# A change to a kernel

A Trainium2 kernel in raw Bass. Each change is traced through the code before it is run; then its result is given, and at the end why.

## The inputs

From the reference program:

~~~python
D_MODEL = 1024
BATCH = 1
SEQ = 512
DEPTH = 1
CHUNK = 64
Q_BLOCK = 128
PLE_DIM = 256
D_MIX = D_MODEL
D_ATTN = D_MIX // 2
D_CONV = D_MIX - D_ATTN
N_HEADS_A = 4
HEAD_DIM_V = D_ATTN // N_HEADS_A
HEAD_DIM_QK = HEAD_DIM_V // 2
CONV_WIDTH = 3
N_IN_PARTS = 8
D_IN = 4 * D_ATTN + 4 * D_CONV
EPS = 1e-6
SUBLN_EPS = 1e-5
DEPTH_2 = 2
N_MIXERS = 2
FOURIER_GROUPS = 4
FOURIER_GROUP_DIM = D_MODEL // FOURIER_GROUPS
RET_HEADS = 4
RET_QK_DIM = D_MODEL // RET_HEADS
RET_V_DIM = 2 * RET_QK_DIM
RET_CHUNK = 128
ROPE_BASE = 10000.0
D_FF = -(-8 * D_MODEL // (3 * 256)) * 256
_drawn_inputs = setup_inputs
def setup_inputs(seed=0):
    out = dict(first_inputs(seed))
    for name, value in second_inputs(seed + 1).items():
        if name != "x":
            out[name + "_2"] = value
    return out
def setup_inputs(seed=0):
    import zlib
    import numpy as np
    out = dict(_drawn_inputs(seed))
    spreads = {}
    factors = {'lambda_k1': 4.164,
     'lambda_q2': 4.39,
     'subln_gain': 6.354,
     'post_norm_gain': 4.275,
     'ple_norm_gain': 7.597,
     'b_ada_2': 5.312,
     'norm_mix_g_2': 44.333,
     'norm_ffn_g_2': 8.0,
     'final_norm_g_2': 8.049,
     'b_ada_final_2': 4.289}
    for name, (base, spread) in spreads.items():
        noise = np.random.default_rng([zlib.crc32(name.encode()), seed]).standard_normal(out[name].shape)
        drawn = base * np.exp(spread * noise) if base else spread * noise
        out[name] = __import__('jax').numpy.asarray(drawn.astype(out[name].dtype))
    for name, factor in factors.items():
        out[name] = (out[name] * factor).astype(out[name].dtype)
    return out
~~~

## The kernel

This version passes the check below. Parts that the changes do not touch are left out, as marked.

~~~python
import concourse.bass as bass
from concourse import mybir
from contextlib import ExitStack
P = 128
S = 512
D = 1024
KD = D // P
# ... lines 8 to 13 stand in the diff
LAM_INIT = 0.2
N_ADA = 14
ADA_RING = 2
ADA_LAG = 6
COL = {}
NCOL = 0
for _name, _n in (("pre", KD), ("post", KD), ("ple", KD), ("final", KD), ("subln", 1), ("conv", 3 * NH),
                  ("c", KD), ("b_ada", N_ADA * KD), ("mix", 2 * KD), ("ffn", 2 * KD), ("lam", 4 * 64),
                  ("slope", NH), ("ident", P)):
    COL[_name] = NCOL
    NCOL += _n
# ... lines 25 to 34 left out
CH = {}
_c = 0
for _name, _n in (("body", 8 * NH), ("out", 8), ("ple", 2), ("gate", 8), ("dft1", 1), ("dft2", 4), ("fout", 8),
                  ("up0a", 24), ("down0a", 12), ("up0b", 20), ("down0b", 10),
                  ("ret", 12), ("retbody", 16 * (NH - 1)), ("retout", 4),
                  ("up1a", 24), ("down1a", 12), ("up1b", 20), ("down1b", 10)):
    CH[_name] = _c
    _c += _n
# ... lines 43 to 49 stand in the diff
    TI[_name] = _c
    _c += _n
AUX = {}
_c = 0
for _name, _n in (("pre", 1), ("body", 7 * NH), ("post", 1), ("ada4", 1), ("ple", 1), ("four", 1), ("ada5", 1),
                  ("ada6", 1), ("ffn0", 1), ("ada7", 1), ("ada", 6), ("rnorm", 1),
                  ("ret", 2 * NH), ("ffn1", 1), ("final", 1)):
    AUX[_name] = _c
    _c += _n
# ... lines 59 to 69 left out
def build(nc, W, ADA, XT, PT, COLS, DIST, ROPE, DECAY, OUT):
# ... lines 71 to 73 left out
    with ctx:
        def sb(name, shape, dt=fp32):
            return ctx.enter_context(nc.sbuf_tensor(name, shape, dt))
        def sem(name):
            return ctx.enter_context(nc.semaphore(name))
        w_raw = sb("w_raw", [P, RING, 1024])
        w_hi = sb("w_hi", [P, RING, 1024], f32r)
        w_lo = sb("w_lo", [P, RING, 1024], f32r)
# ... lines 82 to 84 left out
        a_hi = sb("a_hi", [P, KD, S], f32r)
        a_lo = sb("a_lo", [P, KD, S], f32r)
        b_hi = sb("b_hi", [P, 12, S], f32r)
        b_lo = sb("b_lo", [P, 12, S], f32r)
# ... lines 89 to 94 left out
        small = sb("small", [P, 64])
        mod = sb("mod", [P, N_ADA * KD])
        gs = sb("gs", [P, 5 * KD])
        scr = sb("scr", [P, 9216])
        banks = ctx.enter_context(nc.psum_tensor("banks", [P, 8, 512], fp32))
        aux = banks[:, 7, :]
        ident = cols[:, COL["ident"]:COL["ident"] + P]
        zero, eps6, eps5, neglam, gsub = (small[:, n:n + 1] for n in range(5))
        lamv = small[:, 6:8]
        mx, nmx, rsum, rrec, c1 = (small[:, n:n + 2] for n in (8, 10, 12, 14, 16))
        lamp = small[:, 18:20]
# ... lines 106 to 112 stand in the diff
        Q, K, VB, ZA, dist, bias = (area(n) for n in range(6))
        SC = area(6, 4).rearrange("p (u m) s -> p u m s", m=2)
        WT = area(10, 2)
        CG = area(12)
        G = scr[:, 13 * S:14 * S + 2]
        lamt = scr[:, 15 * S:15 * S + 256]
        MIX, E = area(0, 8), area(8, 8)
        PV = scr[:, 16 * S:18 * S]
        GT = [tmp[:, 0, :], tmp[:, 1, :], area(16), area(17)]
        XG = {"pre": area(6, 8), "four": area(0, 8), "ffn0": area(10, 8), "rnorm": area(10, 8), "ffn1": area(10, 8)}
        KQ = ada_raw[:, :, :].rearrange("p a (b s) -> p (a b) s", s=S)
# ... lines 124 to 129 stand in the diff
        RT = area(12, 4)
        raw_in = [sem(f"raw_in{s}") for s in range(RING)]
        whi = sem("whi")
        wlo = sem("wlo")
        w_used = sem("w_used")
        ada_in = [sem(f"ada_in{s}") for s in range(ADA_RING)]
        ada_sum = sem("ada_sum")
        x_in = [sem(f"x_in{m}") for m in range(KD)]
        cols_in, p_in, dist_in, rope_in, dec_in = (
            sem(n) for n in ("cols_in", "p_in", "dist_in", "rope_in", "dec_in"))
        const = sem("const")
        link_s = sem("dve_link")
        tile_ready = sem("tile_ready")
        bank_read = [sem(f"bank_read{b}") for b in range(4)]
        aux_ready, aux_free = sem("aux_ready"), sem("aux_free")
        sq_ready, sq_added, r_ready = sem("sq_ready"), sem("sq_added"), sem("r_ready")
        xg_s = sem("xg_s")
        h_ready, h_hi, a_ready = sem("h_ready"), sem("h_hi"), sem("a_ready")
        lam_in, lam_e = sem("lam_in"), sem("lam_e")
        za_t, sc_ready, sc_read, nm_ready, ex_ready, w_ready = (
            sem(n) for n in ("za_t", "sc_ready", "sc_read", "nm_ready", "ex_ready", "w_ready"))
        v_hi, wt_hi, pv_ready, o_copied, o_sq, o_r, o_out, mix_hi, mix_ready = (
            sem(n) for n in ("v_hi", "wt_hi", "pv_ready", "o_copied", "o_sq", "o_r", "o_out", "mix_hi",
                             "mix_ready"))
        zc_t, cv_out = sem("zc_t"), sem("cv_out")
# ... lines 155 to 161 stand in the diff
            sem(n) for n in ("rot", "rot_hi", "rot_ready", "vv_hi", "gg_t", "pd", "pd_hi", "y_sum",
                             "y_cen", "y_sq", "y_qs", "y_r", "y_f", "y_hi", "y_ready"))
        out_done = sem("out_done")
        block = ctx.enter_context(nc.Block())
        NORMS = dict(pre=0, post=1, ple=2, four=3, ffn0=4, rnorm=5, ffn1=6, final=7)
        APPLY = dict(pre=0, four=1, ffn0=2, rnorm=3, ffn1=4)
        def col(name, n=0, k=1):
            return cols[:, COL[name] + n:COL[name] + n + k]
        def wait_tile(eng, at, t):
            eng.wait_ge(tile_ready, at("tile", t + 1))
        def read_out(ins, t):
            ins.then_inc(bank_read[t % 4], 1)
        def wait_read(eng, at, t):
            eng.wait_ge(bank_read[t % 4], at("bank", t // 4 + 1))
        flat = At()
        @block.sync
        def _(sp):
            def load_w(at, c, first=False):
                if not first:
                    sp.wait_ge(wlo, at("chunk", c - RING + 1))
                src = W[c] if at.i is None else W[bass.ds(at("chunk", c), 1), :, :].rearrange("a p n -> (a p) n")
                sp.dma_start(w_raw[:, c % RING, :], src).then_inc(raw_in[c % RING], 16)
            def load_ada(at, a, first=False):
                if not first:
                    sp.wait_ge(ada_sum, at("ada", a - ADA_RING + 1))
                src = ADA[a] if at.i is None else ADA[bass.ds(at("ada", a), 1), :, :].rearrange("a p n -> (a p) n")
                sp.dma_start(ada_raw[:, a % ADA_RING, :], src).then_inc(ada_in[a % ADA_RING], 16)
# ... lines 189 to 214 left out
        def _(pool):
            def lo_part(at, c, first=False):
                pool.wait_ge(whi, at("chunk", c + 1))
                pool.tensor_tensor(w_lo[:, c % RING, :], w_raw[:, c % RING, :],
                                   w_hi[:, c % RING, :].bitcast(fp32), ALU.subtract).then_inc(wlo, 1)
# ... lines 220 to 227 left out
        def _(act):
            act.dma_start(cols[:, :], COLS).then_inc(cols_in, 16)
            act.dma_start(dist, DIST).then_inc(dist_in, 16)
            def split_w(at, c, first=False):
                if c >= N_CHUNK:
                    return
                act.wait_ge(raw_in[c % RING], at("slot", 16 * (c // RING + 1)))
                if not first:
                    act.wait_ge(w_used, at("chunk", c - RING + 1))
                act.activation(w_hi[:, c % RING, :], w_raw[:, c % RING, :], ACT.Copy).then_inc(whi, 1)
            def square(at, v, m, src):
                if m >= 3:
                    act.wait_ge(sq_added, 6 * v + m - 2)
                dst = sqsum[:, :] if m == 0 else sq[:, m % 2, :]
                act.activation(dst, src, ACT.Square).then_inc(sq_ready, 1)
            def rsqrt(u, n, eps, done, at=flat):
                act.preload_act_table_set("natural_log_exp_and_others")
                act.wait_ge(aux_ready, at("aux", u + 1))
                act.activation(rinv[:, :], aux, ACT.Ln, bias=eps, scale=1.0 / n).then_inc(aux_free, 1)
                act.wait_ge(aux_free, at("aux", u + 1))
                act.activation(rinv[:, :], rinv[:, :], ACT.Exp, scale=-0.5).then_inc(done, 1)
            def norm_hi(v, shift, c=None, first_chunks=False, after=None):
                for m in range(KD):
# ... lines 251 to 255 left out
                    act.activation(a_hi[:, m, :], tmp[:, m % 2, :], ACT.Identity, bias=shift(m)).then_inc(h_hi, 1)
# ... lines 257 to 268 left out
            act.activation(ctanh, col("c", 0, KD), ACT.Tanh, scale=0.5).then_inc(lam_e, 1)
            act.wait_ge(lam_in, 1)
            act.activation(lamv, lamp, ACT.Exp).then_inc(lam_e, 1)
            t0, c0 = TI["body"], CH["body"]
# ... lines 273 to 278 left out
            def weights_hi(at, b):
                n = (b + 1) * P
                act.wait_ge(aux_ready, at("aux", AUX["body"] + 1 + b + 1))
                act.activation(b_hi[:, 9 + b % 2, 0:n], aux[:, 0:n], ACT.Copy).then_inc(wt_hi, 1)
            with act.Fori(0, NH) as i:
# ... lines 284 to 291 left out
                act.activation(tmp[:, 1, :], banks[:, 3, :], ACT.Tanh, scale=0.5).then_inc(za_t, 1)
                exps(at, 1)
                act.wait_ge(aux_ready, at("aux", AUX["body"] + 1))
                act.activation(b_hi[:, 8, :], aux, ACT.Copy).then_inc(v_hi, 1)
# ... lines 296 to 309 left out
                act.activation(tmp[:, 1, :], banks[:, 3, :], ACT.Tanh, scale=0.5).then_inc(zc_t, 1)
                act.wait_ge(pv_ready, at("one", 1))
                act.activation(sq[:, 0, :], banks[:, 4, :], ACT.Copy).then_inc(o_copied, 1)
                act.activation(sqsum[:, :], banks[:, 4, :], ACT.Square).then_inc(o_sq, 1)
                act.wait_ge(cv_out, at("one", 1))
                act.activation(b_hi[:, bass.ds(i + 4, 1), :].rearrange("p a s -> p (a s)"), tmp[:, 0, :], ACT.Copy,
                               scale=0.5).then_inc(mix_hi, 1)
# ... lines 317 to 319 left out
                act.activation(b_hi[:, bass.ds(i, 1), :].rearrange("p a s -> p (a s)"), tmp[:, 0, :],
                               ACT.Copy).then_inc(mix_hi, 1)
            act.dma_start(PV, PT).then_inc(p_in, 16)
            act.wait_ge(p_in, 16)
            act.activation(b_hi[:, 8:10, :].rearrange("p k s -> p (k s)"), PV, ACT.Copy).then_inc(p_hi, 1)
            c0, t0 = CH["out"], TI["out"]
# ... lines 326 to 343 left out
            for m in range(2, KD):
# ... lines 345 to 349 left out
                if m >= 3:
                    act.wait_ge(x_new, m - 2)
                    act.activation(a_hi[:, m - 3, :], X[:, m - 3, :], ACT.Copy).then_inc(xg_hi, 1)
            for m in range(5, KD):
                act.wait_ge(x_new, m + 1)
                act.activation(a_hi[:, m, :], X[:, m, :], ACT.Copy).then_inc(xg_hi, 1)
            c0, t0 = CH["gate"], TI["gate"]
# ... lines 357 to 368 left out
            for n in range(8):
                if n not in (3, 7):
                    split_w(flat, c0 + n + 4)
                if n == 1:
                    rsqrt(AUX["ple"], D, eps6, r_ready)
                if n >= 3:
                    for m in ((0, 1, 2, 3) if n == 3 else (n,)):
                        gate_tile(m)
                        if n == 3 and m == 0:
                            split_w(flat, c0 + n + 4)
                        if m:
                            gate_square(m - 1)
            gate_square(7)
# ... lines 382 to 403 stand in the diff
                if n < 7:
                    split_w(flat, c0 + n + 4)
                if n >= 3:
                    residual_squares(4, t0, (0, 1, 2, 3) if n == 3 else (n,))
            def up_body(at, c, t, j):
                for n in range(2):
                    split_w(at, c + 2 * n + 4)
                    wait_tile(act, at, t + 2 * n)
                    act.activation(T2[:, n, :], banks[:, (t + 2 * n) % 4, :], ACT.Tanh, scale=0.5).then_inc(hid_t, 1)
                    split_w(at, c + 2 * n + 5)
                    act.wait_ge(hid_f, at("hid", j + n + 1))
                    if at.i is None:
                        dst = b_hi[:, j % FT % HALF[0] + n, :]
                    else:
                        dst = b_hi[:, bass.ds(at("hid", j % FT % HALF[0] + n), 1), :].rearrange("p a s -> p (a s)")
                    act.activation(dst, HD[:, n, :], ACT.Copy, scale=0.5).then_inc(hid_hi, 1)
# ... lines 420 to 442 left out
            act.dma_start(scr[:, 8 * S:10 * S], ROPE).then_inc(rope_in, 16)
            rsqrt(AUX["rnorm"], D, eps6, r_ready)
            norm_hi(3, vector(6), CH["ret"] + 3)
            def keys_queries(at, c, t):
# ... lines 447 to 452 left out
                for n in range(4):
                    act.wait_ge(rot, at("four", n + 1))
                    act.activation(b_hi[:, n, :], RT[:, 1 + 2 * (n % 2), :], ACT.Copy).then_inc(rot_hi, 1)
            def head(at, c, t):
                for n in range(3):
                    split_w(at, c + n + 4)
                for n in range(4):
                    wait_tile(act, at, t + n)
                    act.activation(b_hi[:, 4 + n, :], banks[:, (t + n) % 4, :], ACT.Copy).then_inc(vv_hi, 1)
                split_w(at, c + 3 + 4)
                c, t = c + 4, t + 4
                for n in range(3):
# ... lines 465 to 467 left out
                    act.activation(RT[:, n, :], banks[:, (t + n) % 4, :], ACT.Tanh, scale=0.5).then_inc(gg_t, 1)
                for n in range(4):
                    act.wait_ge(pd, at("four", n + 1))
                    act.activation(b_hi[:, 8 + n, :], tmp[:, n % 2, :], ACT.Copy).then_inc(pd_hi, 1)
# ... lines 472 to 474 left out
                act.activation(RT[:, 3, :], banks[:, t % 4, :], ACT.Tanh, scale=0.5).then_inc(gg_t, 1)
            def group_norm(at, c, early):
# ... lines 477 to 485 left out
                for n in range(4):
                    act.wait_ge(y_f, at("four", n + 1))
                    act.activation(b_hi[:, 8 + n, :], Y[:, n, :], ACT.Copy, scale=0.5).then_inc(y_hi, 1)
# ... lines 489 to 494 left out
            c0, t0 = CH["retbody"], TI["retbody"]
# ... lines 496 to 504 left out
            c0, t0 = CH["retout"], TI["retout"]
# ... lines 506 to 514 left out
        def _(dve):
            linked = [0]
            def link(ins, at=flat):
                linked[0] += 1
                ins.then_inc(link_s, 1)
                dve.wait_ge(link_s, at("link", linked[0]))
            steps = [0]
            def ada(at=flat, k=1):
                for _ in range(k):
                    a = steps[0]
                    steps[0] += 1
                    f = a % KD
                    dve.wait_ge(ada_in[a % ADA_RING], at("adaslot", 16 * (a // ADA_RING + 1)))
                    src = ada_raw[:, a % ADA_RING, :]
                    if f == 0:
                        ins = dve.tensor_scalar(ada_acc[:, :], src, cact[:, 0:1], None, ALU.mult)
                    else:
                        dve.wait_ge(ada_sum, at("ada", a))
                        ins = dve.scalar_tensor_tensor(out=ada_acc[:, :], in0=src, scalar=cact[:, f:f + 1],
                                                       in1=ada_acc[:, :], op0=ALU.mult, op1=ALU.add)
                    ins.then_inc(ada_sum, 1)
            def ada_out(u, g, at=flat):
                dve.wait_ge(aux_ready, at("aux", u + 1))
                if at.i is None:
                    dst, b = mod[:, KD * g:KD * g + KD], col("b_ada", KD * g, KD)
                else:
                    dst = mod[:, bass.ds(at("eight", KD * g), KD)]
                    b = cols[:, bass.ds(at("eight", COL["b_ada"] + KD * g), KD)]
                dve.tensor_tensor(dst, aux[:, 0:KD], b, ALU.add).then_inc(aux_free, 1)
            def add_square(v, m):
# ... lines 545 to 549 left out
                dve.tensor_tensor(sqsum[:, :], sqsum[:, :], sq[:, m % 2, :], ALU.add).then_inc(sq_added, 1)
            def gained(name, m, g):
                dve.tensor_scalar(XG[name][:, m, :], X[:, m, :], g(m), None, ALU.mult).then_inc(xg_s, 1)
            def norm_apply(name, a, shift, after=None):
                dve.wait_ge(r_ready, NORMS[name] + 1)
                dve.wait_ge(xg_s, 8 * a + 8)
                def lo(m):
                    dve.wait_ge(h_hi, 8 * a + m + 1)
                    dve.scalar_tensor_tensor(out=a_lo[:, m, :], in0=tmp[:, m % 2, :], scalar=shift(m),
                                             in1=a_hi[:, m, :].bitcast(fp32), op0=ALU.add,
                                             op1=ALU.subtract).then_inc(a_ready, 1)
# ... lines 561 to 585 left out
                        add_square(v, m - 1)
                        if name:
                            wait_read(dve, flat, t0 + m - 1)
                            gained(name, m - 1, gain(a))
                    if m == KD - 1 and name:
                        wait_read(dve, flat, t0 + m)
                        gained(name, m, gain(a))
            dve.memset(zero, 0.0)
# ... lines 594 to 599 stand in the diff
                gained("pre", m, lambda m: col("pre", m))
                add_square(0, m)
            norm_apply("pre", 0, lambda m: zero)
            lt = lamt.rearrange("p (a n) -> p a n", a=4)
            lc = col("lam", 0, 256).rearrange("p (a n) -> p a n", a=4)
            link(dve.tensor_tensor(lt[:, 0:2, :], lc[:, 0:2, :], lc[:, 2:4, :], ALU.mult))
            dve.tensor_reduce(lamp, lt[:, 0:2, :], AX.X, ALU.add).then_inc(lam_in, 1)
            dve.wait_ge(lam_e, 1)
            link(dve.tensor_scalar(ctanh, ctanh, 1.0, 0.5, ALU.add, ALU.mult))
            link(dve.tensor_tensor(cact, ctanh, col("c", 0, KD), ALU.mult))
# ... lines 610 to 613 left out
            link(dve.tensor_scalar(gple, col("ple", 0, KD), 0.5, None, ALU.mult))
# ... lines 615 to 618 left out
            def softmax_a(at, b):
                n = (b + 1) * P
                dve.wait_ge(sc_ready, at("unit", b + 1))
                for m in range(2):
                    dve.scalar_tensor_tensor(out=SC[:, b % 2, m, 0:n], in0=banks[:, 5 + m, 0:n], scalar=0.125,
                                             in1=bias[:, 3 * P - P * b:S], op0=ALU.mult,
                                             op1=ALU.add).then_inc(sc_read, 1)
# ... lines 626 to 628 left out
            def softmax_b(at, b):
# ... lines 630 to 636 left out
                dve.scalar_tensor_tensor(out=WT[:, b % 2, 0:n], in0=SC[:, b % 2, 1, 0:n], scalar=c1[:, 0:1],
                                         in1=WT[:, b % 2, 0:n], op0=ALU.mult, op1=ALU.add).then_inc(w_ready, 1)
            def weights_lo(at, b):
                n = (b + 1) * P
                dve.wait_ge(wt_hi, at("unit", b + 1))
                dve.tensor_tensor(b_lo[:, 9 + b % 2, 0:n], aux[:, 0:n], b_hi[:, 9 + b % 2, 0:n].bitcast(fp32),
                                  ALU.subtract).then_inc(aux_free, 1)
            base = linked[0]
            per_link = 1 + 4 * 4 + 4 + 1
            with dve.Fori(0, NH) as i:
                at = At(i, chunk=8, tile=8, bank=2, aux=7, unit=4, one=1, two=2, eight=8, link=per_link,
                        ada=8, adaslot=64)
# ... lines 649 to 659 left out
                dve.tensor_tensor(b_lo[:, 8, :], aux, b_hi[:, 8, :].bitcast(fp32), ALU.subtract).then_inc(aux_free, 1)
# ... lines 661 to 689 left out
                dve.scalar_tensor_tensor(out=b_lo[:, bass.ds(i + 4, 1), :].rearrange("p a s -> p (a s)"),
                                         in0=tmp[:, 0, :], scalar=0.5,
                                         in1=b_hi[:, bass.ds(i + 4, 1), :].rearrange("p a s -> p (a s)").bitcast(fp32),
                                         op0=ALU.mult, op1=ALU.subtract).then_inc(mix_ready, 1)
# ... lines 694 to 702 left out
                dve.tensor_tensor(b_lo[:, bass.ds(i, 1), :].rearrange("p a s -> p (a s)"), tmp[:, 0, :],
                                  b_hi[:, bass.ds(i, 1), :].rearrange("p a s -> p (a s)").bitcast(fp32),
                                  ALU.subtract).then_inc(mix_ready, 1)
# ... lines 706 to 711 left out
            dve.tensor_tensor(b_lo[:, 8:10, :].rearrange("p k s -> p (k s)"), PV,
                              b_hi[:, 8:10, :].rearrange("p k s -> p (k s)").bitcast(fp32),
                              ALU.subtract).then_inc(p_ready, 1)
# ... lines 715 to 722 left out
            t1 = TI["ple"]
            def xg_lo(m):
                dve.wait_ge(xg_hi, m + 1)
                dve.tensor_tensor(a_lo[:, m, :], X[:, m, :], a_hi[:, m, :].bitcast(fp32),
                                  ALU.subtract).then_inc(xg_ready, 1)
            dve.wait_ge(r_ready, 2)
            for m in range(KD):
# ... lines 730 to 733 left out
                dve.scalar_tensor_tensor(out=X[:, m, :], in0=tmp[:, m % 2, :], scalar=col("post", m), in1=X[:, m, :],
                                         op0=ALU.mult, op1=ALU.add).then_inc(x_new, 1)
# ... lines 736 to 746 left out
            dve.wait_ge(aux_free, AUX["body"] + 7 * NH)
            scale_columns(1, col("mix", 0, KD), 1)
            for m in range(4, KD):
                wait_read(dve, flat, t1 + m)
# ... lines 751 to 753 left out
            for n in range(8):
                ada()
                if n >= 3:
                    for m in ((0, 1, 2, 3) if n == 3 else (n,)):
                        wait_read(dve, flat, t0 + m)
                        dve.wait_ge(e_ready, m + 1)
                        link(dve.scalar_tensor_tensor(out=E[:, m, :], in0=GT[m % 4], scalar=1.0,
                                                      in1=E[:, m, :], op0=ALU.add, op1=ALU.mult))
                        dve.tensor_tensor(X[:, m, :], X[:, m, :], E[:, m, :], ALU.add).then_inc(x_new, 1)
                        if m:
                            add_square(3, m - 1)
                            gained("four", m - 1, gain(1))
            dve.wait_ge(x_new, 2 * KD)
# ... lines 767 to 785 stand in the diff
                ada()
                if n >= 3:
                    if n == 3:
                        dve.wait_ge(aux_free, AUX["ada5"] + 1)
                        scale_columns(2, col("ffn", 0, KD), 4)
                    residuals(t0, (0, 1, 2, 3) if n == 3 else (n,), 2, 4, "ffn0", 2)
            def up_body(at, t, j):
                for n in range(2):
                    dve.wait_ge(hid_t, at("hid", j + n + 1))
                    g, u = (t + 2 * n) % 4, (t + 2 * n + 1) % 4
                    read_out(dve.scalar_tensor_tensor(out=SG[:, n, :], in0=T2[:, n, :], scalar=1.0,
# ... lines 797 to 802 left out
                    if at.i is None:
                        hi, lo = b_hi[:, k, :], b_lo[:, k, :]
                    else:
                        hi, lo = (b[:, bass.ds(at("hid", k), 1), :].rearrange("p a s -> p (a s)") for b in (b_hi, b_lo))
                    read_out(dve.scalar_tensor_tensor(out=lo, in0=HD[:, n, :], scalar=0.5, in1=hi.bitcast(fp32),
                                                      op0=ALU.mult, op1=ALU.subtract), u)
            def swiglu(layer, v, a_in, with_ada):
                g0 = 6 * layer
                norm_apply(f"ffn{layer}", a_in, vector(g0 + 3))
                for part, n_hid in zip("ab", HALF):
# ... lines 813 to 833 left out
                    elif layer == 0:
                        dve.wait_ge(aux_free, AUX["ada"] + 6)
# ... lines 836 to 842 left out
            def rotate(at, t):
                def rot_lo(n):
                    dve.wait_ge(rot_hi, at("four", n + 1))
                    dve.tensor_tensor(b_lo[:, n, :], RT[:, 1 + 2 * (n % 2), :], b_hi[:, n, :].bitcast(fp32),
                                      ALU.subtract).then_inc(rot_ready, 1)
                for n in range(2):
# ... lines 849 to 857 left out
                    dve.tensor_tensor(RT[:, 1, :], RT[:, 0, :], RT[:, 1, :], ALU.subtract).then_inc(rot, 1)
# ... lines 859 to 864 left out
                    dve.tensor_tensor(RT[:, 3, :], RT[:, 2, :], RT[:, 3, :], ALU.add).then_inc(rot, 1)
                rot_lo(2)
                rot_lo(3)
            def gate(at, n, tt):
# ... lines 869 to 897 left out
            def group_norm(at, t):
                for n in range(4):
# ... lines 900 to 906 left out
                    elif n == 3:
                        dve.tensor_tensor(sqsum[:, :], sqsum[:, :], Y[:, 3, :], ALU.add).then_inc(y_sum, 1)
# ... lines 909 to 911 left out
                for n in range(4):
                    dve.tensor_tensor(Y[:, n, :], Y[:, n, :], rinv[:, :], ALU.subtract).then_inc(y_cen, 1)
                for n in range(1, 4):
# ... lines 915 to 917 left out
                    dve.tensor_tensor(sqsum[:, :], sqsum[:, :], sq[:, n % 2, :], ALU.add).then_inc(y_qs, 1)
# ... lines 919 to 926 left out
                for n in range(4):
                    dve.wait_ge(y_hi, at("four", n + 1))
                    dve.scalar_tensor_tensor(out=b_lo[:, 8 + n, :], in0=Y[:, n, :], scalar=0.5,
                                             in1=b_hi[:, 8 + n, :].bitcast(fp32), op0=ALU.mult,
                                             op1=ALU.subtract).then_inc(y_ready, 1)
# ... lines 932 to 954 left out
            for m in range(KD):
                link(dve.tensor_tensor(tmp[:, m % 2, :], X[:, m, :], rinv[:, :], ALU.mult))
                dve.tensor_scalar(X[:, m, :], tmp[:, m % 2, :], gs[:, m:m + 1], mod[:, 12 * KD + m:12 * KD + m + 1],
                                  ALU.mult, ALU.add).then_inc(x_done, 1)
        @block.tensor
        def _(pe):
            pos = [0, 0]
            def chunk_begins(at, width):
                c, q = pos
                slot = c % RING
                begins = q == 0
                if begins:
                    pe.wait_ge(wlo, at("chunk", c + 1))
# ... lines 968 to 972 left out
            def mul(at, bank, x_hi, x_lo, first, last, done=False):
                begins, hi, lo = chunk_begins(at, P)
                out = banks[:, bank, :]
                mm = pe.matmul(out, lo, x_hi, start=first, stop=False)
                if begins:
                    mm.then_inc(w_used, 1)
                pe.matmul(out, hi, x_lo, start=False, stop=False)
                mm = pe.matmul(out, hi, x_hi, start=False, stop=last)
                if done:
                    mm.then_inc(tile_ready, 1)
            def wait_bank(at, t):
                if t >= 4:
                    pe.wait_ge(bank_read[t % 4], at("bank", t // 4))
            def gemm(at, t0, M, ks, rhs, ready=None, first_outer=True, hook=None):
                seen, opened = set(), set()
                order = gemm_order(len(ks), M, ks, first_outer)
                n_of = {}
                for n, (k, m) in enumerate(order):
                    if ready and k not in seen:
                        seen.add(k)
                        ready(k)
                    if m not in opened:
                        opened.add(m)
                        wait_bank(at, t0 + m)
                        n_of[m] = 0
                    hi, lo = rhs(k)
                    n_of[m] += 1
                    mul(at, (t0 + m) % 4, hi, lo, n_of[m] == 1, n_of[m] == len(ks), n_of[m] == len(ks))
                    if hook:
                        hook(n)
# ... lines 1003 to 1017 left out
            def ada_reduce(at, u, g):
                pe.wait_ge(ada_sum, at("ada", KD * (g + 1)))
                pe.wait_ge(aux_free, at("aux", u))
                for f in range(KD):
                    mm = pe.matmul(aux[:, f:f + 1], ada_acc[:, f * P:(f + 1) * P], ones[:, 0:1], start=True, stop=True)
                mm.then_inc(aux_ready, 1)
# ... lines 1024 to 1026 left out
            def scores(at, b):
# ... lines 1028 to 1033 left out
                for m in range(2):
                    p = slice(64 * m, 64 * m + 64)
                    mm = pe.matmul(banks[:, 5 + m, 0:n], Q[p, b * P:(b + 1) * P], K[p, 0:n], start=True, stop=True)
                mm.then_inc(sc_ready, 1)
            def transpose_v(at):
                wait_read(pe, at, t0 + 2)
                pe.wait_ge(aux_free, at("aux", A0))
                for s in range(TB):
                    mm = pe.transpose(aux[:, s * P:(s + 1) * P], VB[:, s * P:(s + 1) * P], ident)
                mm.then_inc(aux_ready, 1)
            def transpose_w(at, b):
                pe.wait_ge(w_ready, at("unit", b + 1))
                pe.wait_ge(aux_free, at("aux", A0 + 1 + b))
                for s in range(b + 1):
                    mm = pe.transpose(aux[:, s * P:(s + 1) * P], WT[:, b % 2, s * P:(s + 1) * P], ident)
                mm.then_inc(aux_ready, 1)
            def values(at, b):
                pe.wait_ge(aux_free, at("aux", A0 + 2 + b))
                out = banks[:, 4, b * P:(b + 1) * P]
                for s in range(b + 1):
# ... lines 1054 to 1058 left out
                    mm = pe.matmul(out, v1, w1, start=False, stop=(s == b))
                if b == TB - 1:
                    mm.then_inc(pv_ready, 1)
# ... lines 1062 to 1090 left out
            gemm(flat, t0, 4, range(KD), rhs_a, lambda k: pe.wait_ge(a_ready, k + 1))
            scores(flat, 0)
            with pe.Fori(0, NH - 1) as i:
                at = At(i, **per)
                body_rest(at)
                for n in range(8, 12):
                    body_head(at, n, (lambda q: body_tail(at, q)) if n == 8 else None)
                    if n == 10:
# ... lines 1099 to 1101 left out
                        for m in range(2):
                            p = slice(64 * m, 64 * m + 64)
                            mm = pe.matmul(banks[:, 5 + m, 0:P], Q[p, 0:P], K[p, 0:P], start=True, stop=True)
                        mm.then_inc(sc_ready, 1)
            last = At(NH - 1, **per)
# ... lines 1107 to 1111 left out
            gemm(flat, TI["out"], KD, ATT_KS, rhs_b, mix_wait, hook=lambda n: body_tail(last, n))
# ... lines 1113 to 1122 left out
            gemm_e(TI["ple"])
            def gate_wait(k):
                pe.wait_ge(xg_ready, k + 1)
            def gate_hook(n):
                if n == 15:
                    norm_stats(2, "ple")
            gemm(flat, TI["gate"], KD, range(KD), rhs_a, gate_wait, True, gate_hook)
            norm_stats(3, "four")
            ada_reduce(flat, AUX["ada5"], 5)
            t0 = TI["dft1"]
            slot = CH["dft1"] % RING
# ... lines 1134 to 1187 stand in the diff
                for part, n_hid in zip("ab", HALF):
                    c, t = CH[f"up{layer}{part}"], TI[f"up{layer}{part}"]
                    assert pos[0] == c
                    first = 1 if part == "a" else 0
                    if first:
                        gemm(flat, t, 4, range(KD), rhs_a, lambda k: pe.wait_ge(a_ready, KD * a_in + k + 1),
                             hook=lambda n: ada_reduce(flat, AUX["ada7"], 7) if n == 15 and with_ada else None)
                    with pe.Fori(0, n_hid // 2 - first) as i:
                        at = At(i, chunk=4, tile=4, bank=1, ada=8, aux=1)
                        gemm(at, t + 4 * first, 4, range(KD), rhs_a, None, False)
# ... lines 1198 to 1204 left out
                    gemm(flat, base_t, KD, range(n_hid), rhs_b, lambda k: wait_read(pe, flat, t + 2 * k + 1),
# ... lines 1206 to 1208 left out
            def token_major(at, t0):
                for k in range(KD):
                    for tt in range(TB):
                        if k == 0:
                            wait_bank(at, t0 + tt)
                        if tt == 0:
                            begins, wh, wl = chunk_begins(at, S)
                        c = slice(tt * P, (tt + 1) * P)
                        out = banks[:, (t0 + tt) % 4, :]
                        mm = pe.matmul(out, a_hi[:, k, c], wl, start=(k == 0), stop=False)
                        if begins and tt == 0:
                            mm.then_inc(w_used, 1)
                        pe.matmul(out, a_lo[:, k, c], wh, start=False, stop=False)
                        mm = pe.matmul(out, a_hi[:, k, c], wh, start=False, stop=(k == KD - 1))
                        if k == KD - 1:
                            mm.then_inc(tile_ready, 1)
# ... lines 1225 to 1230 left out
            def head(at, t):
# ... lines 1232 to 1237 left out
                for s in range(TB):
# ... lines 1239 to 1242 left out
                    for d in range(2):
# ... lines 1244 to 1246 left out
                        mm = pe.matmul(out, b_hi[:, d, c], b_hi[:, 2 + d, :], start=False, stop=(d == 1))
                    mm.then_inc(tile_ready, 1)
# ... lines 1249 to 1254 left out
                for n in range(4):
                    wait_bank(at, t + n)
                    out = banks[:, (t + n) % 4, :]
                    for s in range(TB):
# ... lines 1259 to 1263 left out
                        mm = pe.matmul(out, b_hi[:, 4 + s, c], b_hi[:, 8 + s, :], start=False, stop=(s == 3))
                    mm.then_inc(tile_ready, 1)
            gemm(flat, TI["ret"], 4, range(KD), rhs_a, lambda k: pe.wait_ge(a_ready, 3 * KD + k + 1))
# ... lines 1267 to 1276 left out
            for n in range(2):
                group_stats(At(NH - 1, **PER), n)
            pos[0] = CH["retout"]
            gemm(flat, TI["retout"], KD, range(4), lambda k: rhs_b(8 + k),
                 lambda k: pe.wait_ge(y_ready, 4 * (NH - 1) + k + 1))
            norm_stats(6, "ffn1")
            swiglu(1, 4, False)
            norm_stats(7, "final")
# ... lines 1285 to 1290 stand in the diff
        for k, m in gemm_order(K, M, ks, first_outer):
            tile(w, k0 + k, cols[m] if cols else m * P)
    for j in range(NH):
        gemm(w_in, KD, 8, None, j == 0, 0, [part * 512 + j * P for part in range(8)])
    gemm(w_out, KD, KD, ATT_KS)
    gemm(w_ple_proj, 2, KD, None, False)
    gemm(w_ple_gate, KD, KD)
    for w in dfts:
# ... lines 1299 to 1305 stand in the diff
            for b in range(n_hid // 2):
                f = k0 + 2 * b
                cols = [f * P, FF + f * P, (f + 1) * P, FF + (f + 1) * P]
                gemm(w_ffn_in[layer], KD, 4, None, k0 == 0 and b == 0, 0, cols)
            gemm(w_ffn_out[layer], n_hid, KD, None, True, k0)
            k0 += n_hid
    swiglu(0)
    for h in range(NH + 1):
        if h < NH:
            gemm(w_ret_in, KD, 4, None, True, 0, [1024 + h * 256, 1024 + h * 256 + P, h * 256, h * 256 + P])
        if h:
            gemm(w_ret_out, 4, KD, None, True, 4 * (h - 1))
        if h < NH:
# ... lines 1319 to 1321 left out
            gemm(w_ret_in, KD, 4, None, False, 0, [4096 + h * 512 + n * P for n in range(4)])
    swiglu(1)
    assert len(tiles) == 8 * N_CHUNK, (len(tiles), 8 * N_CHUNK)
    out = np.empty((N_CHUNK, P, 8, P), np.float32)
    for n, t in enumerate(tiles):
        out[n // 8, :, n % 8] = t
    return out.reshape(N_CHUNK, P, 1024)
def tables():
    import numpy as np
# ... lines 1331 to 1340 stand in the diff
    a = (inv[:, None] * t[None, :].astype(np.float32)).astype(np.float32)
    rope = np.concatenate([np.cos(a), np.sin(a)], 1).astype(np.float32)
    h = np.arange(NH)[:, None, None]
    d = np.arange(896)[None, None, :] - 3 * P - np.arange(P)[None, :, None]
    fwd, bwd = np.log1p(-2.0 ** (-5.0 - h)), np.log1p(-2.0 ** (-5.0 - (NH - 1 - h)))
    decay = (np.where(d >= 0, np.exp(d * fwd), np.exp(-d * bwd)) / 16).astype(np.float32)
    return dfts, dist, rope, decay
def kernel(**inputs):
    import numpy as np
# ... lines 1350 to 1352 left out
    dfts, dist, rope, decay = tables()
# ... lines 1354 to 1362 left out
    ada = np.concatenate([groups(a["w_ada_2"][0]), groups(a["w_ada_2"][1]), groups(a["w_ada_final_2"])])
# ... lines 1364 to 1370 left out
        np.broadcast_to(lam, (P, 256)), np.broadcast_to(slopes, (P, NH)), np.eye(P, dtype=np.float32),
# ... lines 1372 to 1382 left out
~~~

## The check

Each version is built for the chip and then run in the instruction-level simulator with its race detector on. The run must end, and the outputs must be finite and agree with the reference within bounds. A version can fail by a data race, a semaphore race, a deadlock, NaN or inf, wrong values, a read of memory that it has not written, or a refusal by the build. The simulator fills memory that was never written with NaN and refuses most reads of bytes that still belong to an earlier tile. The race detector takes semaphore waits and drains, with what follows from them, as order. Queue order serves between TensorE's matmuls and transposes, except in the row-tile case below; on another engine it does not order a compute instruction's write after an earlier compute instruction's read, whatever the distance. It also counts as data races, when nothing orders them, two engines on one PSUM bank and 32-partition quadrant, reads included; two matmuls from different row tiles of one tiling mode into one bank and quadrant; and two Pool instructions in which different Q7 cores both read or both write the same 16 partitions, the cores being counted from each operand's start partition. A wait on an engine's compute instruction covers its earlier compute instructions. Most reads of SBUF or PSUM bytes last written under another tensor's name are refused, padding included.

## Change 1, to the kernel above

~~~diff
--- before.py
+++ after.py
@@ -8,6 +8,7 @@
 NH = 4
 FF = 2816
 FT = FF // P
+NF = S // 2 + 2
 HALF = (12, FT - 12)
 TB = S // P
 RING = 4
@@ -43,7 +44,7 @@
 N_CHUNK = _c
 TI = {}
 _c = 0
-for _name, _n in (("body", 8 * NH), ("out", 8), ("ple", 8), ("gate", 8), ("dft1", 16), ("dft2", 8), ("fout", 8),
+for _name, _n in (("body", 8 * NH), ("out", 8), ("ple", 8), ("gate", 8), ("dft1", 8), ("dft2", 8), ("fout", 8),
                   ("up0a", 24), ("down0a", 8), ("up0b", 20), ("down0b", 8),
                   ("ret", 20), ("retbody", 28 * (NH - 1)), ("retout", 8),
                   ("up1a", 24), ("down1a", 8), ("up1b", 20), ("down1b", 8)):
@@ -106,7 +107,7 @@
         cact = small[:, 24:32]
         ctanh = small[:, 32:40]
         gple = small[:, 40:48]
-        cwork = small[:, 48:56]
+        but0, minus_but0, flip = (small[:, n:n + 1] for n in (48, 49, 50))
         def area(n, k=1):
             v = scr[:, n * S:(n + k) * S]
             return v if k == 1 else v.rearrange("p (k s) -> p k s", k=k)
@@ -124,6 +125,8 @@
         T2 = area(0, 2)
         SG = area(2, 2)
         HD = area(4, 2)
+        FM = area(0, 4)
+        FU = area(4, 4)
         GG, Y = area(0, 4), area(4, 4)
         COS, SIN = area(8), area(9)
         DEC = scr[:, 10 * S:10 * S + 896]
@@ -155,7 +158,7 @@
         p_hi, p_ready = sem("p_hi"), sem("p_ready")
         x_new, xg_hi, xg_ready, e_copied, e_ready, gt = (
             sem(n) for n in ("x_new", "xg_hi", "xg_ready", "e_copied", "e_ready", "gt"))
-        z_hi, f_hi = sem("z_hi"), sem("f_hi")
+        z_hi, f_sum, f_hi, f_ready = (sem(n) for n in ("z_hi", "f_sum", "f_hi", "f_ready"))
         hid_t, hid_s, hid_f, hid_hi, hid_ready = (sem(n) for n in ("hid_t", "hid_s", "hid_f", "hid_hi", "hid_ready"))
         x_done = sem("x_done")
         rot, rot_hi, rot_ready, vv_hi, gg_t, pd, pd_hi, y_sum, y_cen, y_sq, y_qs, y_r, y_f, y_hi, y_ready = (
@@ -382,22 +385,28 @@
             rsqrt(AUX["four"], D, eps6, r_ready)
             t1 = TI["dft1"]
             def z_group(g):
-                for z in range(4 * g, 4 * g + 4):
+                for z in range(2 * g, 2 * g + 2):
                     wait_tile(act, flat, t1 + z)
-                    dst = b_hi[:, z, :] if z < 12 else a_hi[:, z - 12, :]
-                    act.activation(dst, banks[:, (t1 + z) % 4, :], ACT.Copy).then_inc(z_hi, 1)
+                    act.activation(b_hi[:, z, :], banks[:, (t1 + z) % 4, :], ACT.Copy).then_inc(z_hi, 1)
             norm_hi(1, vector(0), c0 + 11, after=lambda m: z_group((m - 3) // 2) if m in (3, 5, 7) else None)
             c0 = CH["dft1"]
             z_group(3)
             split_w(flat, c0 + 4)
             c0, t0 = CH["dft2"], TI["dft2"]
-            for m in range(KD):
-                if m == KD - 1:
+            for g in range(NH):
+                if g == NH - 1:
                     for n in range(3):
                         split_w(flat, c0 + n + 4)
-                wait_tile(act, flat, t0 + m)
-                dst = a_hi[:, 4 + m, :] if m < 4 else b_hi[:, m - 4, :]
-                act.activation(dst, banks[:, (t0 + m) % 4, :], ACT.Copy).then_inc(f_hi, 1)
+                wait_tile(act, flat, t0 + 2 * g)
+                src = banks[:, (t0 + 2 * g) % 4, 0:NF]
+                act.activation(FU[:, 2 * (g % 2), 0:NF], src, ACT.Copy)
+                read_out(act.activation(FU[:, 2 * (g % 2) + 1, 0:NF], src, ACT.Identity, scale=flip, bias=zero), t0 + 2 * g)
+                for n in range(2):
+                    if n == 0:
+                        act.wait_ge(f_sum, g + 1)
+                    else:
+                        wait_read(act, flat, t0 + 2 * g + 1)
+                    act.activation(a_hi[:, 2 * g + n, :], FM[:, 2 * (g % 2) + n, :], ACT.Copy).then_inc(f_hi, 1)
             split_w(flat, c0 + 3 + 4)
             c0, t0 = CH["fout"], TI["fout"]
             for n in range(8):
@@ -594,6 +603,9 @@
             dve.memset(eps6, 1e-6)
             dve.memset(eps5, 1e-5)
             dve.memset(ones[:, :], 1.0).then_inc(const, 1)
+            for v, row0, rest in ((but0, 0.0, 1.0), (minus_but0, 0.0, -1.0), (flip, 1.0, -1.0)):
+                link(dve.memset(v, rest))
+                link(dve.memset(v[0:1, :], row0))
             dve.wait_ge(cols_in, 16)
             for m in range(KD):
                 dve.wait_ge(x_in[m], 16)
@@ -767,19 +779,40 @@
             gained("four", 7, gain(1))
             td = TI["dft1"]
             def z_group(g):
-                for z in range(4 * g, 4 * g + 4):
+                for z in range(2 * g, 2 * g + 2):
                     dve.wait_ge(z_hi, z + 1)
-                    hi, lo = (b_hi[:, z, :], b_lo[:, z, :]) if z < 12 else (a_hi[:, z - 12, :], a_lo[:, z - 12, :])
-                    read_out(dve.tensor_tensor(lo, banks[:, (td + z) % 4, :], hi.bitcast(fp32), ALU.subtract), td + z)
+                    read_out(dve.tensor_tensor(b_lo[:, z, :], banks[:, (td + z) % 4, :],
+                                               b_hi[:, z, :].bitcast(fp32), ALU.subtract), td + z)
             norm_apply("four", 1, vector(0), lambda m: z_group((m - 3) // 2) if m in (3, 5, 7) else None)
             ada_out(AUX["ada5"], 5)
             z_group(3)
             t0 = TI["dft2"]
-            for m in range(KD):
-                ada()
-                dve.wait_ge(f_hi, m + 1)
-                hi, lo = (a_hi[:, 4 + m, :], a_lo[:, 4 + m, :]) if m < 4 else (b_hi[:, m - 4, :], b_lo[:, m - 4, :])
-                read_out(dve.tensor_tensor(lo, banks[:, (t0 + m) % 4, :], hi.bitcast(fp32), ALU.subtract), t0 + m)
+            def fourier_lo(g):
+                for n in range(2):
+                    dve.wait_ge(f_hi, 2 * g + n + 1)
+                    dve.tensor_tensor(a_lo[:, 2 * g + n, :], FM[:, 2 * (g % 2) + n, :],
+                                      a_hi[:, 2 * g + n, :].bitcast(fp32), ALU.subtract).then_inc(f_ready, 1)
+            for g in range(NH):
+                ada(k=2)
+                tz, tc = t0 + 2 * g, t0 + 2 * g + 1
+                zs, flipped, cs = FU[:, 2 * (g % 2), :], FU[:, 2 * (g % 2) + 1, :], banks[:, tc % 4, :]
+                A, B = FM[:, 2 * (g % 2), :], FM[:, 2 * (g % 2) + 1, :]
+                low, mirrored, back = slice(0, S // 2 + 1), slice(S // 2 + 1, S), slice(S // 2 - 1, 0, -1)
+                wait_read(dve, flat, tz)
+                wait_tile(dve, flat, tc)
+                if g >= 2:
+                    dve.wait_ge(f_ready, 2 * (g - 1))
+                dve.scalar_tensor_tensor(out=A[:, low], in0=zs[:, low], scalar=minus_but0, in1=cs[:, low],
+                                         op0=ALU.mult, op1=ALU.add)
+                dve.scalar_tensor_tensor(out=A[:, mirrored], in0=zs[:, back], scalar=but0, in1=cs[:, back],
+                                         op0=ALU.mult, op1=ALU.add).then_inc(f_sum, 1)
+                dve.scalar_tensor_tensor(out=B[:, low], in0=cs[:, low], scalar=but0, in1=zs[:, low],
+                                         op0=ALU.mult, op1=ALU.add)
+                read_out(dve.scalar_tensor_tensor(out=B[:, mirrored], in0=cs[:, back], scalar=but0,
+                                                  in1=flipped[:, back], op0=ALU.mult, op1=ALU.add), tc)
+                if g:
+                    fourier_lo(g - 1)
+            fourier_lo(NH - 1)
             ada_out(AUX["ada6"], 6)
             t0 = TI["fout"]
             for n in range(8):
@@ -1134,54 +1167,60 @@
             for g in range(NH):
                 pe.wait_ge(a_ready, KD + 2 * g + 2)
                 for tt in range(TB):
-                    t = t0 + g * 4 + tt
-                    wait_bank(flat, t)
+                    t = t0 + 2 * g + tt // 2
+                    if tt % 2 == 0:
+                        wait_bank(flat, t)
                     for k in range(2):
-                        if g == 0 and tt == 0 and k == 0:
+                        begins = g == 0 and tt == 0 and k == 0
+                        if begins:
                             pe.wait_ge(wlo, CH["dft1"] + 1)
                         xh, xl = (a[:, 2 * g + k, tt * P:(tt + 1) * P] for a in (a_hi, a_lo))
-                        wh, wl = (w[:, slot, k * S:(k + 1) * S] for w in (w_hi, w_lo))
-                        out = banks[:, t % 4, :]
+                        wh, wl = (w[:, slot, k * S:k * S + 2 * P] for w in (w_hi, w_lo))
+                        out = banks[:, t % 4, (tt % 2) * 2 * P:(tt % 2 + 1) * 2 * P]
                         mm = pe.matmul(out, xh, wl, start=(k == 0), stop=False)
-                        if g == 0 and tt == 0 and k == 0:
+                        if begins:
                             mm.then_inc(w_used, 1)
                         pe.matmul(out, xl, wh, start=False, stop=False)
                         mm = pe.matmul(out, xh, wh, start=False, stop=(k == 1))
-                    mm.then_inc(tile_ready, 1)
-            t1 = TI["dft2"]
+                    if tt % 2:
+                        mm.then_inc(tile_ready, 1)
+            td, t1 = t0, TI["dft2"]
             c0 = CH["dft2"]
-            for b in range(4):
-                wait_bank(flat, t1 + b)
             begun = set()
-            for m in range(KD):
-                t = t1 + m
-                wait_bank(flat, t)
-                g, half = divmod(m, 2)
-                for n in range(8):
-                    part, tt = divmod(n, 4)
-                    c = c0 + n // 2
-                    z = g * 4 + tt
-                    Zh, Zl = (b_hi[:, z, :], b_lo[:, z, :]) if z < 12 else (a_hi[:, z - 12, :], a_lo[:, z - 12, :])
-                    lc = slice(part * 256 + half * P, part * 256 + half * P + P)
-                    wc = slice((n % 2) * S, (n % 2 + 1) * S)
-                    wh, wl = w_hi[:, c % RING, wc], w_lo[:, c % RING, wc]
-                    new = c not in begun
-                    if new:
-                        begun.add(c)
-                        pe.wait_ge(wlo, c + 1)
-                    out = banks[:, t % 4, :]
-                    mm = pe.matmul(out, Zh[:, lc], wl, start=(n == 0), stop=False)
-                    if c == c0 and new:
-                        mm.then_inc(w_used, 1)
-                    elif m == KD - 1 and n in (2, 4, 6):
-                        mm.then_inc(w_used, 1)
-                    pe.matmul(out, Zl[:, lc], wh, start=False, stop=False)
-                    mm = pe.matmul(out, Zh[:, lc], wh, start=False, stop=(n == 7))
+            def table(g, tt, cos):
+                c = c0 + 2 * cos + tt // 2
+                new, last = c not in begun, g == NH - 1 and tt % 2 == 0 and c > c0
+                if new:
+                    begun.add(c)
+                    pe.wait_ge(wlo, c + 1)
+                w = slice((tt % 2) * S, (tt % 2) * S + NF)
+                return new and c == c0 or last, w_hi[:, c % RING, w], w_lo[:, c % RING, w]
+            def token_sums(out, g, tt, cs, used, wh, wl):
+                z, o = 2 * g + tt // 2, (tt % 2) * 2 * P
+                Zh, Zl = (b[:, z, o + cs.start:o + cs.stop] for b in (b_hi, b_lo))
+                mm = pe.matmul(out, Zh, wl, start=(tt == 0), stop=False)
+                if used:
+                    mm.then_inc(w_used, 1)
+                pe.matmul(out, Zl, wh, start=False, stop=False)
+                return pe.matmul(out, Zh, wh, start=False, stop=(tt == TB - 1))
+            for g in range(NH):
+                tz, tc = t1 + 2 * g, t1 + 2 * g + 1
+                for n in range(2):
+                    wait_read(pe, flat, td + 2 * g + n)
+                wait_bank(flat, tz)
+                sine, cosine = banks[:, tz % 4, 0:NF], banks[:, tc % 4, 0:NF]
+                for tt in range(TB):
+                    token_sums(sine, g, tt, slice(P, 2 * P), *table(g, tt, 0))
+                wait_bank(flat, tc)
+                for tt in range(TB):
+                    used, wh, wl = table(g, tt, 1)
+                    mm = token_sums(sine[0:1, :], g, tt, slice(P, P + 1), used, wh, wl)
+                    if tt == TB - 1:
+                        mm.then_inc(tile_ready, 1)
+                    mm = token_sums(cosine, g, tt, slice(0, P), False, wh, wl)
                 mm.then_inc(tile_ready, 1)
             pos[0] = CH["fout"]
-            def f_rhs(k):
-                return (a_hi[:, 4 + k, :], a_lo[:, 4 + k, :]) if k < 4 else (b_hi[:, k - 4, :], b_lo[:, k - 4, :])
-            gemm(flat, TI["fout"], KD, range(KD), f_rhs, lambda k: wait_read(pe, flat, t1 + k),
+            gemm(flat, TI["fout"], KD, range(KD), rhs_a, lambda k: pe.wait_ge(f_ready, k + 1),
                  hook=lambda n: ada_reduce(flat, AUX["ada6"], 6) if n == 7 else None)
             norm_stats(4, "ffn0")
             def swiglu(layer, a_in, with_ada):
@@ -1285,6 +1324,7 @@
 def weight_stream(w_in, w_out, w_ple_proj, w_ple_gate, w_fourier_out, w_ret_in, w_ret_out, w_ffn_in, w_ffn_out, dfts):
     import numpy as np
     tiles = []
+    fourier_rows = np.concatenate([g * 256 + np.r_[0:129, 255:128:-1] for g in range(NH)])
     def tile(w, k, c):
         tiles.append(w[k * P:(k + 1) * P, c:c + P])
     def gemm(w, K, M, ks=None, first_outer=True, k0=0, cols=None):
@@ -1299,7 +1339,7 @@
         for k in range(w.shape[0] // P):
             for c in range(4):
                 tile(w, k, c * P)
-    gemm(w_fourier_out, KD, KD)
+    gemm(w_fourier_out[fourier_rows], KD, KD)
     def swiglu(layer):
         k0 = 0
         for n_hid in HALF:
@@ -1331,10 +1371,11 @@
     j = np.arange(256)
     ang = 2 * np.pi * (np.outer(j, j) % 256) / 256
     scale = (S * 256) ** -0.5
-    feat = np.concatenate([np.cos(ang), np.sin(ang)], 1) * scale
+    feat = np.zeros((256, S))
+    feat[:, :256] = np.concatenate([np.cos(ang[:, :129]), np.sin(ang[:, 1:P])], 1) * scale
     t = np.arange(S)
     ang = 2 * np.pi * (np.outer(t, t) % S) / S
-    dfts = [a.astype(np.float32) for a in (feat, np.cos(ang), -np.sin(ang))]
+    dfts = [a.astype(np.float32) for a in (feat, np.sin(ang), np.cos(ang))]
     p, u = np.arange(P)[:, None], np.arange(S)[None, :] - 3 * P
     dist = np.where(u // 64 <= p // 64, -np.abs(p - u).astype(np.float64), -1e30).astype(np.float32)
     inv = np.float32(10000.0) ** (-np.arange(P, dtype=np.float32) / np.float32(P))
~~~

### Trace

**Step 1. The hunks, in order.**
- `NF = 258`; `TI["dft1"]` goes from 16 to 8 tiles.
- `cwork` (`small` 48:56) is replaced by `but0, minus_but0, flip` (columns 48 to 50).
- `FM = area(0, 4)` and `FU = area(4, 4)` are new views of `scr`; semaphores `f_sum` and `f_ready` are new.
- ACT: `z_group` takes two tiles into `b_hi[:, 0..7]`. In dft2, the sine bank goes to `FU` twice, then `FM` to `a_hi`.
- DVE: three two-part memsets; a smaller `z_group`; four combining instructions per group into `FM`; `fourier_lo` into `a_lo`.
- PE: dft1 packs two token blocks per bank; dft2 builds a sine and a cosine bank per group, with partition 0 of the sine bank redone; fout reads `rhs_a`.
- Host: permuted fout rows, a packed feature table, and sin before cos.

**Step 2. Tile numbers.** The starts are body 0, out 32, ple 40, gate 48, dft1 56, dft2 64, fout 72. dft1 emits `t = t0 + 2 * g + tt // 2`, eight tiles, with `tile_ready` raised at odd `tt`. DVE `z_group(0..3)` makes eight `read_out`s, two per bank. dft2 raises `tile_ready` twice per group and has one `read_out` by ACT (tz) and one by DVE (tc). For bank 0, tile 60 is read by DVE (count 16) and tile 64 by ACT (17). Tile 64 starts only after `wait_bank`, 64//4 = 16, so the two increments are ordered.

**Step 3. dft1 packing.** Output columns are 0:256 for even `tt` and 256:512 for odd. Does the second `start=(k == 0)` destroy the first half? The PSUM page of the Trainium skill states that such a start clears bits over the bank, not data. The first half has had both its `k` terms by then, so its values stay. All 512 columns are written before ACT copies the tile.

**Step 4. Arithmetic.** `feat` has cosines 0..128 (129 columns) and sines 1..127 (127), 256 in all. In `token_sums`, columns 0:128 give cosine features. Columns 128:256 give cosine 128 in row 0 and sine k in row k. The sine product leaves a useless row 0, then `sine[0:1, :]` with `slice(P, P + 1)` and the cosine table restarts it, so row 0 becomes C128.
- `A[low]` = cs − zs, except row 0 = cs.
- `A[mirrored]`, s = 257..511, reads `back` = 255..1, 255 elements on both sides: cs + zs, except row 0 = cs.
- `B[low]`: row 0 = C128, else cs + zs = feature 256 − k.
- `B[mirrored]`: row 0 = C128 unflipped, else cs − zs.

`fourier_rows` is 0..128, then 255..129. So block 2g is A, and block 2g+1 is feature 128, then 256 − k. The values agree. The highest index that the DVE combinations read in `FU` or the banks is 256, below NF = 258, so they read nothing unwritten.

**Step 5. The row 0 restart.** Does clearing bits on quadrant 0 spoil rows 1 to 31? Their sums are complete after `stop=(tt == TB - 1)`, and only partition 0 is written afterwards. Its own start overwrites and the later terms accumulate. The interleaved cosine matmuls go to another bank. All matmuls of dft1 and dft2 contract 128 partitions, so there are no differing row tiles among them. A one-column f32r stationary operand is new among the printed lines; the Trainium skill states no minimum width, and its PSUM page covers partial quadrants. The even moving width 258 raises no conflict with any stated limit.

**Step 6. Weight slots.** `table` maps sin to chunks c0, c0+1 and cos to c0+2, c0+3, matching the order `feat, sin, cos`. `w_used` increments are: first use of c0; then g = 3 with sine tt=2, cosine tt=0 and cosine tt=2. Each marks the previous chunk finished, because all earlier matmuls that read it precede on PE. Four increments are made, as in the old loop.

**Step 7. Deadlock.** ACT at g = 3 first does `split_w` for c0+4..c0+6, before reading tile 70. Can PE reach its g = 3 increments? It needs reads of tiles 62, 63, 66 and 67. The last two are ACT and DVE work of g = 1. DVE at g = 1 needs ACT's tile 66 read and, for `fourier_lo(0)`, `f_hi` ≥ 2 from ACT g = 0. Nothing there depends on ACT g = 3. DVE g = 2 waits `f_ready` ≥ 2 from `fourier_lo(0)`, already issued in g = 1. At the end, `split_w(c0 + 7)` needs fout to begin, which needs `f_ready` ≥ 1 and bank reads that ACT has made before it. No cycle closes.

**Step 8. Buffer reuse.** `FU` slot 0 is rewritten by ACT at g = 2. Its DVE readers at g = 0 precede the tc `read_out`, for which ACT waited in `wait_read(act, flat, t0 + 2 * g + 1)`. `FM` slot 0 is rewritten by DVE at g = 2: ACT's reads are covered by `f_hi` waits in `fourier_lo(0)`, DVE's own reads by `dve.wait_ge(f_ready, 2 * (g - 1))` = 2. At g = 3 the value is 4, again both increments.

`XG["four"]` shared areas 0..7. Its DVE reads feed `tmp`, which ACT turns into `h_hi`, for which DVE waits (`h_hi, 8 * a + m + 1`) before dft2. The line carrying ACT's wait is left out, but ACT must have it to read `tmp`. Later `T2`, `SG` and `HD` follow tiles of up0a, downstream of every `f_ready`.

`a_hi` is rewritten after `wait_tile` for dft2, which follows all dft1 matmuls on PE; `a_lo` likewise through `wait_tile(dve, flat, tc)`. PE reads both after `f_ready`.

**Step 9. RAW and PSUM.** ACT's first `FU` copy has no increment, but the second's `read_out` follows it, and a wait on an engine's compute instruction covers its earlier compute instructions. `f_sum` sits on the second half of A, the tc `read_out` on the second half of B; ACT waits for each before copying. `tile_ready` for tz is raised by the last row 0 matmul, after which PE writes only tc's bank. ACT in tz and DVE in tc use different banks. Each DVE combination has one PSUM input.

**Step 10. New constants and ada.** `link` orders each `memset(v, rest)` before `memset(v[0:1, :], row0)`, and `linked` counts them before `base`. ACT reads `flip` long after a DVE-driven `h_ready`. `ada(k=2)` in four trips keeps eight steps. No printed line still uses `cwork`.

**Step 11. Weighing.** No fault emerges. The riskiest access is the `sine[0:1, :]` restart in a finished bank, closed by the clear-bits-not-data rule and the late `tile_ready`. Remaining doubt is in builder acceptance of the one-column stationary operand and of the −1 step slices. The forecast is a pass.

Verdict before the run: it passes the check (chance of passing: 82 in 100).

### Result

The version passed the check.

## Why change 1 passed

A near version was refused by the build:

~~~text
AssertionError: scalar_tensor_tensor: in0 and in1 cannot both be in PSUM; an instruction reads at most one non-scalar input from PSUM (copy one to SBUF first)
  line 1417, in kernel: build(nc, OUT=out, **aps)
  line 519, in build: @block.vector
  line 800, in _: dve.scalar_tensor_tensor(out=A[:, low], in0=zs[:, low], scalar=minus_but0, in1=cs[:, low],
~~~

From that version to this one (the hunks that bear on the fault; one other is left out):

~~~diff
--- before.py
+++ after.py
@@ -127,5 +127,5 @@
         HD = area(4, 2)
         FM = area(0, 4)
-        FU = area(4, 2)
+        FU = area(4, 4)
         GG, Y = area(0, 4), area(4, 4)
         COS, SIN = area(8), area(9)
@@ -399,8 +399,12 @@
                         split_w(flat, c0 + n + 4)
                 wait_tile(act, flat, t0 + 2 * g)
-                act.activation(FU[:, g % 2, 0:NF], banks[:, (t0 + 2 * g) % 4, 0:NF], ACT.Copy,
-                               scale=flip).then_inc(fu, 1)
+                src = banks[:, (t0 + 2 * g) % 4, 0:NF]
+                act.activation(FU[:, 2 * (g % 2), 0:NF], src, ACT.Copy)
+                read_out(act.activation(FU[:, 2 * (g % 2) + 1, 0:NF], src, ACT.Identity, scale=flip, bias=zero), t0 + 2 * g)
                 for n in range(2):
-                    wait_read(act, flat, t0 + 2 * g + n)
+                    if n == 0:
+                        act.wait_ge(f_sum, g + 1)
+                    else:
+                        wait_read(act, flat, t0 + 2 * g + 1)
                     act.activation(a_hi[:, 2 * g + n, :], FM[:, 2 * (g % 2) + n, :], ACT.Copy).then_inc(f_hi, 1)
             split_w(flat, c0 + 3 + 4)
@@ -792,7 +796,8 @@
                 ada(k=2)
                 tz, tc = t0 + 2 * g, t0 + 2 * g + 1
-                zs, cs = banks[:, tz % 4, :], banks[:, tc % 4, :]
+                zs, flipped, cs = FU[:, 2 * (g % 2), :], FU[:, 2 * (g % 2) + 1, :], banks[:, tc % 4, :]
                 A, B = FM[:, 2 * (g % 2), :], FM[:, 2 * (g % 2) + 1, :]
                 low, mirrored, back = slice(0, S // 2 + 1), slice(S // 2 + 1, S), slice(S // 2 - 1, 0, -1)
+                wait_read(dve, flat, tz)
                 wait_tile(dve, flat, tc)
                 if g >= 2:
@@ -800,11 +805,10 @@
                 dve.scalar_tensor_tensor(out=A[:, low], in0=zs[:, low], scalar=minus_but0, in1=cs[:, low],
                                          op0=ALU.mult, op1=ALU.add)
+                dve.scalar_tensor_tensor(out=A[:, mirrored], in0=zs[:, back], scalar=but0, in1=cs[:, back],
+                                         op0=ALU.mult, op1=ALU.add).then_inc(f_sum, 1)
                 dve.scalar_tensor_tensor(out=B[:, low], in0=cs[:, low], scalar=but0, in1=zs[:, low],
                                          op0=ALU.mult, op1=ALU.add)
-                dve.wait_ge(fu, g + 1)
-                read_out(dve.scalar_tensor_tensor(out=A[:, mirrored], in0=zs[:, back], scalar=but0,
-                                                  in1=cs[:, back], op0=ALU.mult, op1=ALU.add), tz)
                 read_out(dve.scalar_tensor_tensor(out=B[:, mirrored], in0=cs[:, back], scalar=but0,
-                                                  in1=FU[:, g % 2, back], op0=ALU.mult, op1=ALU.add), tc)
+                                                  in1=flipped[:, back], op0=ALU.mult, op1=ALU.add), tc)
                 if g:
                     fourier_lo(g - 1)
~~~

The riskiest place is the DVE fold. It combines the sine bank and the cosine bank of a group, and both are made in PSUM.

The message states the rule: `in0 and in1 cannot both be in PSUM`. The PSUM page of the Trainium skill agrees and adds that a second PSUM tensor input reads as zeros with no error.

The near version had `zs, cs = banks[:, tz % 4, :], banks[:, tc % 4, :]`. The first instruction, writing `A[:, low]`, therefore took both tensors from PSUM, and the builder refused that line.

This version lets ACT copy the sine bank twice, plain and through `scale=flip`, into SBUF. It then sets `zs, flipped, cs = FU[:, 2 * (g % 2), :], FU[:, 2 * (g % 2) + 1, :], banks[:, tc % 4, :]`. Each of the four combinations keeps only `cs` in PSUM; `but0` and `minus_but0` are SBUF scalars.

The copies need order. `wait_read(dve, flat, tz)` waits on the second copy, which covers the first. `FU` is double-buffered over `area(4, 4)`. ACT rewrites a pair only after `wait_read(act, flat, t0 + 2 * g + 1)` for its earlier use.

The trace in hindsight. The forecast was right. Step 9 decided it: "Each DVE combination has one PSUM input" is what the near version broke, though the step states it without quoting the operands. Steps 8 and 9 close the waits that the SBUF copies need. The result settles step 11's two doubts: the check accepts the one-column stationary operand of the row 0 restart and the step −1 slices. How a chip handles them was not run. Step 8 rested partly on left-out lines for ACT's wait before it reads `tmp`, and said so.

To carry over. When a change makes a VectorE instruction combine two matmul results, trace each tensor input to its memory: at most one may be in PSUM. If the other is first copied to SBUF, check the wait after that copy and the wait before its buffer is reused.
